# A change to a kernel

A Trainium2 kernel in Tile. Each change is traced through the code before it is run; then its result is given, and at the end why.

## The inputs

From the reference program:

~~~python
D_MODEL = 1024
BATCH = 1
SEQ = 256
DEPTH = 2
GRID_W = 64
CTX_LEN = 256
N_EVEN = (DEPTH + 1) // 2
N_ODD = DEPTH // 2
HEAD_DIM = 64
MIX_WIDTH = D_MODEL
HALF_MIX = MIX_WIDTH // 2
Q_BLOCK = 128
ROPE_THETA = 10000.0
EPS = 1e-6
N_MOD = 6
LRU_WIDTH = HALF_MIX
LRU_BLOCKS = LRU_WIDTH // HEAD_DIM
LRU_BLOCK_SIZE = LRU_WIDTH // LRU_BLOCKS
LRU_CONV = 4
LRU_C = 8.0
GQA_Q_HEADS = HALF_MIX // HEAD_DIM
GQA_KV_HEADS = 2
AB_IN = 2 * LRU_WIDTH + (GQA_Q_HEADS + 2 * GQA_KV_HEADS) * HEAD_DIM
HY_WIDTH = HALF_MIX
HY_ORDER = 2
HY_CONV = 3
HY_BANDS = 16
HY_POS_DIM = 1 + 2 * HY_BANDS
HY_FILTER_HIDDEN = 64
HY_TARGET = 1e-2
HY_FAST_PCT = 0.3
HY_SLOW_PCT = 1.5
HY_MIN_DECAY = math.log(HY_TARGET) / HY_SLOW_PCT
HY_MAX_DECAY = math.log(HY_TARGET) / HY_FAST_PCT
HY_SHIFT = 0.05
MLA_HEADS = HALF_MIX // HEAD_DIM
MLA_Q_RANK = D_MODEL // 4
MLA_KV_RANK = D_MODEL // 8
MLA_NOPE = HEAD_DIM
MLA_ROPE = HEAD_DIM // 2
MLA_V = HEAD_DIM
MLA_QK = MLA_NOPE + MLA_ROPE
D_FF = 2816
~~~

The reference program's inputs, by name, type and shape:

~~~text
x: float32 [1, 256, 1024]
c: float32 [1, 1024]
ctx: float32 [1, 256, 1024]
c_ctx: float32 [1024]
mod_w: float32 [2, 1024, 6144]
mod_b: float32 [2, 6144]
norm1_g: float32 [2, 1024]
norm2_g: float32 [2, 1024]
ab_w_in: float32 [1, 1024, 1792]
ab_w_out: float32 [1, 1024, 1024]
lru_conv_w: float32 [1, 4, 512]
lru_conv_b: float32 [1, 512]
lru_w_a: float32 [1, 2, 8, 64, 64]
lru_b_a: float32 [1, 2, 8, 64]
lru_w_x: float32 [1, 2, 8, 64, 64]
lru_b_x: float32 [1, 2, 8, 64]
lru_lambda: float32 [1, 2, 512]
gqa_q_norm: float32 [1, 64]
gqa_k_norm: float32 [1, 64]
ffn_w1: float32 [1, 1024, 2816]
ffn_w3: float32 [1, 1024, 2816]
ffn_w2: float32 [1, 2816, 1024]
cd_w_in: float32 [1, 1024, 1952]
cd_w_out: float32 [1, 1024, 1024]
hy_conv_w: float32 [1, 3, 1536]
hy_conv_b: float32 [1, 1536]
hy_filt_w1: float32 [1, 33, 64]
hy_filt_b1: float32 [1, 64]
hy_filt_w2: float32 [1, 64, 64]
hy_filt_b2: float32 [1, 64]
hy_filt_w3: float32 [1, 64, 2048]
hy_sin_freq: float32 [1, 64]
hy_skip: float32 [1, 2, 512]
mla_q_a_norm: float32 [1, 256]
mla_q_b: float32 [1, 256, 768]
mla_kv_a_norm: float32 [1, 128]
mla_kv_b: float32 [1, 128, 1024]
mla_q_norm: float32 [1, 96]
mla_k_norm: float32 [1, 96]
moe_router: float32 [1, 1024, 8]
moe_w1: float32 [1, 8, 1024, 3584]
moe_w3: float32 [1, 8, 1024, 3584]
moe_w2: float32 [1, 8, 3584, 1024]
~~~

## The kernel

This version passes the check below. Parts that the changes do not touch are left out, as marked.

~~~python
import math
from contextlib import ExitStack
import numpy as np
import concourse.bass as bass
import concourse.tile as tile
from concourse import mybir
from concourse.masks import make_identity
F32 = mybir.dt.float32
F32R = mybir.dt.float32r
I32 = mybir.dt.int32
U32 = mybir.dt.uint32
AF = mybir.ActivationFunctionType
OP = mybir.AluOpType
# ... lines 14 to 16 left out
KD = 8
S = 256
T = 512
W = 2048
DFF = 2816
NE = 8
# ... lines 23 to 46 left out
def _packs():
    where, count = {}, {}
    for n, bl in BLOCKS.items():
        for e in range(NE if n[:3] == 'moe' else 1):
# ... lines 51 to 56 left out
def host_arrays(inp):
# ... lines 58 to 63 left out
    a['par'] = np.ascontiguousarray(np.concatenate([g[n].reshape(-1, 128) for n, _ in _COLS], 0).T)
# ... lines 65 to 84 left out
    for (n, cols), m in COUNT.items():
        a[f'{n}_{cols}'] = np.empty((m * 128, cols), f)
    for (n, e, c0, w, k0, k1), ((_, cols), i) in WHERE.items():
        src = (g[n][0][e] if n[:3] == 'moe' else g[n][0])[k0 * 128:k1 * 128, c0:c0 + w]
        a[f'{n}_{cols}'][i * 128:(i + 1) * 128].reshape(128, k1 - k0, w)[:] = src.reshape(k1 - k0, 128, w).transpose(1, 0, 2)
# ... lines 90 to 97 left out
    cm, sm = angles(32)
    rope = np.concatenate([cg, sg, cm, sm], 1).astype(f)
    a['rope'] = np.ascontiguousarray(rope.reshape(2, 128, 96).transpose(1, 0, 2)).reshape(128, 192)
    t = np.arange(S, dtype=f)[:, None]
    tn = t / f(S - 1)
    bands = np.linspace(1e-4, 15, 16, dtype=f)
    ang = (f(2.0 * math.pi) * t * bands / f(S)).astype(f)
    z = np.concatenate([tn, np.cos(ang), -np.sin(ang)], -1).astype(f)
    zt = np.zeros((64, S), f)
    zt[:33] = z.T
    a['zt'] = zt
    dl = np.abs(np.linspace(math.log(1e-2) / 1.5, math.log(1e-2) / 0.3, 512, dtype=f))
    a['win'] = (np.exp(-tn * dl) + f(0.05)).astype(f)
    th = 2.0 * math.pi * (np.arange(S)[None, :] + 0.5) / 512.0 * np.arange(S)[:, None]
    c, s = np.cos(th).astype(f), np.sin(th).astype(f)
    a['dft'] = np.stack([m.reshape(2, 128, S).transpose(1, 0, 2) for m in (c, s, c.T, s.T)], 1).reshape(128, 2048).copy()
    return a
def program(tc, a, out):
    nc = tc.nc
    V, A, P, TE = nc.vector, nc.scalar, nc.gpsimd, nc.tensor
    uid = [0]
    def nm(s):
        uid[0] += 1
        return f"{s}_{uid[0]}"
    ctx = ExitStack()
    top = ctx.enter_context(tc.tile_pool(name="top", bufs=1))
    wp = ctx.enter_context(tc.tile_pool(name="wp", bufs=1))
    nw = ctx.enter_context(tc.tile_pool(name="nw", bufs=2))
    ps = ctx.enter_context(tc.tile_pool(name="ps", bufs=1, space=PSUM))
# ... lines 127 to 133 stand in the diff
        return ps.tile([128, 2, 512], F32, name=nm("p2"), tag="s2", bufs=2)
    class Halves:
        def __init__(self, tiles, rows, c):
            self.rows = -(-rows // len(tiles))
# ... lines 138 to 143 stand in the diff
            self.done = 0
        def want(self, src, n, split=True, shape=None):
            self.todo.append((src, n, split, shape))
        def pair(self, n):
            return [[wp.tile([128, W // 2], F32R, name=nm(tag), tag=tag, bufs=2 * NH) for _ in range(n)] for tag in ("whi", "wlo")]
        def load(self, r):
            src, n, split, shape = self.todo[self.pos[0]]
            src = src() if callable(src) else src
            if len(r.shape) == 3:
                nc.sync.dma_start(r, src.rearrange("p (j c) -> p j c", c=S))
            elif self.pos[0] >= len(self.todo) - TAIL[0]:
                v, w = [x.rearrange("p (j c) -> p j c", j=shape[0]) for x in (r[:, :n], src)]
                for j in range(shape[0]):
                    nc.sync.dma_start(v[:, j], w[:, j])
            else:
                nc.sync.dma_start(r[:, :n], src)
            self.raw[self.pos[0]] = r
            self.pos[0] += 1
        def load_to(self, j):
            while self.pos[0] <= min(j, len(self.todo) - 1) and self.slots is None:
                self.load(wp.tile([128, W], F32, name=nm("raw"), tag="raw", bufs=NR))
        def fill(self):
            self.lows()
            while self.slots and self.pos[0] < len(self.todo):
                make, held, until = self.slots[0]
                if until is not None and self.pos[0] > until:
                    self.slots.pop(0)
                elif held >= self.pos[1] or (held >= self.done and not self.todo[held][2]):
                    return
                else:
                    self.slots.pop(0)
                    self.slots.append([make, self.pos[0], until])
                    self.load(make())
        def split_to(self, j, lows=True):
            while self.pos[1] <= min(j, len(self.todo) - 1):
                i = self.pos[1]
                self.load_to(i)
                self.fill()
                src, n, split, shape = self.todo[i]
                r = self.raw.pop(i)
                if split:
                    hn = n // min(shape[0], 2)
                    hi, lo = self.other.pop(i, lambda: self.pair(n // hn))()
                    def part(x, a, b):
                        return x[:, a:b] if len(x.shape) == 2 else x[:, a // S:b // S, :]
                    def like(x):
                        return x if len(r.shape) == 2 else x.rearrange("p (j c) -> p j c", c=S)
                    m = TAIL[1].get(len(self.todo) - i, 1)
                    for q in [(a, b) for b in range(m) for a in range(n // hn)]:
                        a, b = q[1] * hn // m, (q[1] + 1) * hn // m
                        h, l = [like(x[q[0]][:, a:b]) for x in (hi, lo)]
                        c = part(r, q[0] * hn + a, q[0] * hn + b)
                        x = A.activation(h, c, AF.Copy)
                        if self.pin:
                            tc.keep_in_program_order(x)
                        self.rest.append((l, c, h, P if (len(self.todo) - i, q[0] + 2 * q[1]) in TAIL[2] else self.low))
                    self.parts[i] = (hi, lo)
                else:
                    self.parts[i] = r
                self.pos[1] += 1
            if lows:
                self.lows()
        def lows(self):
            for l, r, h, low in self.rest:
                x = low.tensor_tensor(l, r, h.bitcast(F32), op=OP.subtract)
                if self.pin:
                    tc.keep_in_program_order(x)
            self.rest = []
        def take(self, la=None):
            la = LA if la is None else la
            i = self.pos[2]
            self.pos[2] += 1
            self.split_to(i + la)
            self.load_to(i + la + NR)
# ... lines 218 to 223 stand in the diff
    ws = Stream()
    want, take, load_to = ws.want, ws.take, ws.load_to
    def colblk(w, c0, n, k0=0, k1=8, e=0):
        (_, cols), i = WHERE[w, e, c0, n, k0, k1]
        return a[f'{w}_{cols}'][i * 128:(i + 1) * 128, :], cols, True, (k1 - k0, n)
    want(a['dft'], W, True, (8, 256))
    FLOW0 = 't + x0 dc t kv t t t t w0 x1 g0 t g1 k e1 t q0 e0 w1 r0 s0 q1 t s1 t B0 t t g3 g2 n0 + n1 F F F G2 L L V F t L V e2 F L V e3 V G3 F r2 L F F V L L L V s2 t F o0 s3 - gl V F L V V t F o1 F L V o2 t F L L V o3 t F t V t t F L L F L V V V t L V'.split()
    seen = set()
    for x in FLOW0:
        b = {'x0': 0, 'x1': 256, 'kv': 1536, 'q0': 1024, 'q1': 1280, 'G0': 512, 'G1': 512, 'G2': 768, 'G3': 768, 'B0': 512, 'B1': 768}.get(x)
        if b is not None and b not in seen:
            seen.add(b)
            want(*colblk('ab_w_in', b, 256))
    for c0 in range(0, 1024, 256):
        want(*colblk('ab_w_out', c0, 256))
    for m0, mn in FFN_PARTS:
        for b in range(mn // 2):
            want(*colblk('ffn_w1', (m0 + 2 * b) * 128, 256))
            want(*colblk('ffn_w3', (m0 + 2 * b) * 128, 256))
        for c0 in range(0, 1024, 256):
            want(*colblk('ffn_w2', c0, 256, m0, m0 + mn))
    for k0 in (0, 4):
        want(*colblk('cd_w_in', 1536, 416, k0, k0 + 4))
    FLOW = '+ l0 t t h0 h1 l1 t h2 l2 t h3 l3 Q2 h4 U Q3 h5 K0 K1 t t t K2 h6 K3 h7 t h8 h9 P h10 t h11 t t t D c a c c a a a c c a c c a a a a c c'.split()
    seen = set()
    for x in FLOW:
        b = x if x[0] != 'h' else f'h{int(x[1:]) // 2}'
        b = b[0] if b[0] in 'QKD' else b
        if b in seen:
            continue
        seen.add(b)
        if b[0] == 'h':
            want(*colblk('cd_w_in', 256 * int(b[1:]), 256))
        elif b == 'Q':
            want(*colblk('mla_q_b', 0, 768, 0, 2))
        elif b == 'K':
            want(*colblk('mla_kv_b', 0, 1024, 0, 1))
        elif b == 'D':
# ... lines 262 to 270 stand in the diff
                for fs in ([(0, 1), (2, 3), (4, 5), (6,)] if small else [(f,) for f in range(7)])]
    moe_w = {n: a[f'{n}_{W}'].rearrange("(e b p) c -> e b p c", e=NE, p=128) for n in ('moe_w1', 'moe_w3', 'moe_w2')}
    def moe_entries(st, units, static):
        def block(n, x, b, small, shape):
            def src():
                if x in static:
                    return moe_w[n][static[x], b]
                return moe_w[n][bass.ds(which[x], 1), b].rearrange("o p c -> (o p) c")
            st.want(src, W, not small, shape)
        for n in range(len(units) + 1):
            if n < len(units):
                x, small, fs = units[n][:3]
                for w in ('moe_w1', 'moe_w3'):
                    for k in range(2):
                        for f in fs:
                            block(w, x, 2 * f + k, small, (4, 512))
            if n:
                x, small, fs = units[n - 1][:3]
                for f in fs:
                    for k in range(2):
                        block('moe_w2', x, 2 * f + k, small, (2, 1024))
    UNITS = units_of(SEQ)
    moe_entries(ws, UNITS, {0: 0})
    par = top.tile([128, NCOL], F32, name="par")
    nc.sync.dma_start(par, a['par'])
    hx = ExitStack()
    mq = hx.enter_context(tc.tile_pool(name="mq", bufs=1))
    hp = hx.enter_context(tc.tile_pool(name="hp", bufs=8))
    fp = ExitStack()
    fpool = fp.enter_context(tc.tile_pool(name="fpool", bufs=1))
# ... lines 301 to 315 left out
    P.memset(ones, 1.0)
    epsb = top.tile([128, 1], F32, name="epsb")
    P.memset(epsb, EPS)
    sc = nw.tile([128, KD, 32], F32, name="sc", tag="sc", bufs=1)
    P.memset(sc, 0.0)
    A.activation(sc[:, :, 0], col('c', 0, 8), AF.Silu)
    A.activation(sc[:, :, 1], col('c_ctx', 0, 8), AF.Silu)
    modc = top.tile([128, 2, 2, 48], F32, name="modc")
    stg = nw.tile([128, 256], F32, name="stg", tag="stg", bufs=1)
# ... lines 325 to 338 left out
    def mod_load(j):
        while mst[0] <= min(j, mst[3] - 1):
            l, g, k = mods[mst[0]]
            pool, tag, b, half = (rings[mst[0] % len(rings)] + (0,))[:4]
            if half:
                if half == 1:
                    mwide[0] = pool.tile([128, W], F32, name=nm("rm"), tag=tag, bufs=b)
                r = mwide[0][:, (half - 1) * 1024:half * 1024]
# ... lines 347 to 351 left out
    def tick(n=1, end=True):
        for _ in range(n):
# ... lines 354 to 356 left out
            if k == 0:
                mst[2] = bank("t")
            r = mraw.pop(j)
            for i in range(4):
                TE.matmul(mst[2][32 * i:32 * i + 32, :256], sc[:, k, :], r[:, i * 256:(i + 1) * 256],
# ... lines 362 to 365 left out
    def tick_end():
        l, g, k = mods[mst[1] - 1]
        A.activation(stg, mst[2][:, :256], AF.Copy)
        q = mst[2][:, 256:]
        for b in range(2):
            TE.transpose(q[:, b * 128:(b + 1) * 128], stg[:, b * 128:(b + 1) * 128], ident)
# ... lines 372 to 382 left out
        return nw.tile([128, T], F32, name=nm("sa"), tag="sa", bufs=1)
    def norm_sq(sa, k, c0=0, c1=T):
        q = sa if k == 0 else nw.tile([128, T], F32, name=nm("sq"), tag="sq", bufs=3)
        A.activation(q[:, c0:c1], xT[:, k, c0:c1], AF.Square)
        if k:
            V.tensor_tensor(sa[:, c0:c1], sa[:, c0:c1], q[:, c0:c1], op=OP.add)
# ... lines 389 to 394 left out
    def rsqrt_dve(p, n, width):
# ... lines 396 to 398 left out
        V.tensor_scalar(y.bitcast(I32), x.bitcast(I32), -0.5, float(0x5f3759df), op0=OP.mult, op1=OP.add)
        for _ in range(3):
# ... lines 401 to 407 left out
    def busy(n, w, p):
        w = w.bitcast(F32)
        for _ in range(n // 3):
# ... lines 411 to 413 left out
    def norm_sums(sa):
        pc = bank()
        TE.matmul(pc, ones, sa, start=True, stop=True)
# ... lines 417 to 438 left out
    def hilo(hi, lo, src):
        A.activation(hi, src, AF.Copy)
        V.tensor_tensor(lo, src, hi.bitcast(F32), op=OP.subtract)
    def norm_apply(pb, l, n, k, hi, lo, s):
# ... lines 443 to 447 left out
        return lambda: V.scalar_tensor_tensor(lo, z, sh, hi.bitcast(F32), op0=OP.add, op1=OP.subtract)
# ... lines 449 to 455 left out
    def mm3(p, wh, wl, xh, xl, first, last):
        TE.matmul(p, wh, xh, start=first, stop=False)
        TE.matmul(p, wh, xl, start=False, stop=False)
        TE.matmul(p, wl, xh, start=False, stop=last)
# ... lines 460 to 464 left out
    rings[:] = [(fpool, "rm", 5)] * 5 + [(mq, "rm", 2)] * 2 + [(wp, "raw", NR, h) for h in (1, 2)] + [(wp, t, 2 * NH) for t in ("whi", "wlo") for _ in range(2)]
# ... lines 466 to 468 left out
    for hf in range(4):
        nc.sync.dma_start(xT[:, 2 * hf:2 * hf + 2], a['xt'][hf * 256:hf * 256 + 256].rearrange("(j p) t -> p j t", p=128))
# ... lines 471 to 475 left out
    def sin_layer(p, bcol):
# ... lines 477 to 480 left out
        V.tensor_scalar(n, n, 12582912.0, None, op0=OP.subtract)
        c1, c2 = 6.28125, 0.0019350051879882812
        c3 = 2.0 * math.pi - c1 - c2
        for c in (c1, c2, c3):
# ... lines 485 to 488 left out
    def filt(o):
# ... lines 490 to 496 left out
        P.memset(fil[0:1, 0, 1, :], 0.0)
# ... lines 498 to 501 left out
    def spectrum(o, im, fil):
        fh = fpool.tile([128, 2, 512], F32R, name=nm("fh"), tag="fh", bufs=2)
        fl = fpool.tile([128, 2, 512], F32R, name=nm("fl"), tag="fl", bufs=2)
        fs = fpool.tile([128, 2, 512], F32, name=nm("fs"), tag="fs", bufs=1)
        if im:
            V.tensor_tensor(fs, fil[:, :, 1, :], fil[:, :, 0, :], op=OP.subtract)
        else:
            (V if o else P).tensor_tensor(fs, fil[:, :, 1, :], fil[:, :, 0, :], op=OP.add)
        A.activation(fh, fs, AF.Copy)
        V.tensor_tensor(fl, fs, fh.bitcast(F32), op=OP.subtract)
# ... lines 512 to 525 left out
    def spectra0():
        for o in range(2):
            for im in range(2):
                for _ in spectrum(o, im, fils[o]):
# ... lines 530 to 533 left out
    BEGIN = 'M a t t b t t D A N t t t t s s s t t t s s B t s s t t s t t'.split()
    if BEGIN[0] == 'M':
        begin.enter_context(tc.manual_schedule(engines={mybir.EngineType.PE}))
    for x in BEGIN[1:]:
# ... lines 538 to 545 left out
        elif x in 'ab':
            p = bank()
# ... lines 548 to 564 left out
    for _ in quarters:
# ... lines 566 to 570 left out
    def cols_fm(evac, x, blocks=(0, 1)):
        for b in blocks:
            bh, bl = take()
            pp = [bank() for _ in range(2)]
# ... lines 575 to 585 left out
        V.tensor_tensor(e, lam, x, op=OP.min)
        A.activation(e, e, AF.Exp)
        V.tensor_scalar(s2, e, 2.0, None, op0=OP.add)
        V.reciprocal(r, s2)
        V.tensor_tensor(e, e, r, op=OP.mult)
        V.tensor_tensor(s2, e, e, op=OP.mult)
# ... lines 592 to 595 left out
        V.tensor_tensor(r, r, e, op=OP.mult)
        V.tensor_scalar(x, x, 0.0, None, op0=OP.max)
        V.scalar_tensor_tensor(nsp, r, 2.0, x, op0=OP.mult, op1=OP.add)
        V.tensor_scalar(nsp, nsp, 8.0, None, op0=OP.mult)
        V.tensor_scalar(nnsp, nsp, -1.0, None, op0=OP.mult)
    xr = mp.tile([128, 4, 2, 260], F32, name="xr", tag="xg")
    P.memset(xr[:, :, :, 0:2], 0.0)
    P.memset(xr[:, :, :, 258:260], 0.0)
# ... lines 604 to 624 left out
    def head_norm(p, nh, g):
# ... lines 626 to 638 left out
        for t in range(2, 4):
# ... lines 640 to 646 left out
            V.tensor_tensor(o1, o1, tm[0], op=OP.subtract)
# ... lines 648 to 651 left out
    def k_side(p):
        A.activation(vv, p[:, :, 128:], AF.Copy)
        kn = head_norm(p, 2, 64)
        for g in range(2):
            q = bank()
# ... lines 657 to 661 left out
    def q_side(p, b):
        qn = head_norm(p, 4, 0)
        for i in range(2):
            q = bank()
            for t in range(4):
                TE.transpose(q[:, t * 128:(t + 1) * 128], qn[t][:, 2 * i:2 * i + 2, :], ident)
            for s in range(2):
# ... lines 669 to 671 left out
                V.tensor_tensor(x[lo], q[hi], x[hi].bitcast(F32), op=OP.subtract)
# ... lines 673 to 681 left out
    def gates(m):
        for ty, dst in ((0, rr), (1, ii)):
            dst[m] = lw()
            for d in range(2):
                p = bank()
# ... lines 687 to 697 left out
        V.scalar_tensor_tensor(tt[m], a2, 1.0, tt[m], op0=OP.add, op1=OP.mult)
# ... lines 699 to 701 left out
    def scans(m):
        (P if m > 1 else V).tensor_tensor(ii[m], ii[m], tt[m], op=OP.mult)
        hf, hb = tt[m][:, 0, :], tt[m][:, 1, :]
        V.tensor_tensor_scan(hf, rr[m][:, 0, :], ii[m][:, 0, :], 0.0, op0=OP.mult, op1=OP.add)
        c0 = lambda t: t[m][:, 1, S - 1::-1]
        c1 = lambda t: t[m][:, 1, T - 1:S - 1:-1]
        V.tensor_tensor_scan(c0(tt), c0(rr), c0(ii), 0.0, op0=OP.mult, op1=OP.add)
        V.tensor_tensor_scan(c1(tt), c1(rr), c1(ii), hb[:, 0:1], op0=OP.mult, op1=OP.add)
        (P if m > 1 else V).tensor_tensor(u[:, m, :], hf, hb, op=OP.add)
# ... lines 711 to 716 left out
    def lru_out(m, gate):
        hf = u[:, m, :]
        P.tensor_tensor(hf, hf, gate[:, m, :], op=OP.mult)
        y[m] = (hp.tile([128, T], F32R, name=nm("hhi"), tag="hhi"), hp.tile([128, T], F32R, name=nm("hlo"), tag="hlo"))
        A.activation(y[m][0], hf, AF.Copy)
        P.tensor_tensor(y[m][1], hf, y[m][0].bitcast(F32), op=OP.subtract)
# ... lines 723 to 729 left out
    def gate_cols(m):
# ... lines 731 to 735 left out
        p = bank("t")
# ... lines 737 to 753 left out
        V.tensor_scalar(nmx, nmx, scale, None, op0=OP.mult)
# ... lines 755 to 761 left out
    def flip(pe, nk, pool):
        pt = pool()
        for s in range(2):
            p = bank()
# ... lines 766 to 777 left out
    def attention(its, keys, scores, scale, pool, last):
# ... lines 779 to 785 left out
        def values(n):
            po[0] = last(n, its[n], pt.pop(n), po[0])
        po = [None]
        def rest():
# ... lines 790 to 798 left out
        return front, turn, values, rest
    its = [(pr, qt) for pr in range(4) for qt in range(4)]
    keys0 = lambda qt: 2 if qt < 2 else 4
    def last0(n, i, pt, po):
        pr, qt = i
        if qt == 0:
            po = bank()
# ... lines 806 to 810 left out
    front, turn, values, _ = attention(its, keys0, scores, 0.125, w4, last0)
    pq, cnt = {}, {'F': 0, 'L': 0, 'V': 0}
    for x in FLOW0:
# ... lines 814 to 827 left out
        elif x in '+-':
            ws.low = P if x == '+' else V
# ... lines 830 to 879 left out
    ws.low = V
    pn = norm_begin()
    ws.other[ws.pos[2] + 5] = lambda: [[x[:, :1024], x[:, 1024:]] for x in [wide(t).rearrange("p a b -> p (a b)") for t in ("ah", "al")]]
# ... lines 883 to 897 left out
    first = [take(0), take(0)]
    h = []
    for m0, mn in FFN_PARTS:
        act = []
        for b in range(mn // 2):
            if m0 + b == 0:
                p1, p3 = [bank(), bank()], bank2()
                h.append(norm_pair(pb, 0, 1, 0))
                for k in range(KD):
                    if k + 1 < KD:
                        h.append(norm_pair(pb, 0, 1, k + 1))
                    for (bh, bl), pq in zip(first, (p1, (p3[:, 0, :], p3[:, 1, :]))):
# ... lines 910 to 912 left out
                ws.split_to(ws.pos[2])
                order.close()
            else:
                bh, bl = take()
                p1 = [bank(), bank()]
# ... lines 918 to 923 left out
            for m in range(2):
                c = slice(m * 128, m * 128 + 128)
                s = ap.tile([128, T], F32, name=nm("fs"), tag="fs", bufs=2)
# ... lines 927 to 938 left out
        for b in range(4):
            bh, bl = take()
            for m in range(2):
                c = slice(m * 128, m * 128 + 128)
                d = 2 * b + m
                p = bank()
# ... lines 945 to 963 left out
    hl_p = ctx.enter_context(tc.tile_pool(name="hl_p", bufs=1))
# ... lines 965 to 978 left out
    pz2 = [bank2() for _ in range(2)]
    pz = [pz2[t // 2][:, t % 2, :] for t in range(4)]
    norm_mix(0)
    for k in range(KD):
# ... lines 983 to 986 left out
        if k == 3:
            ws.split_to(ws.pos[2])
# ... lines 989 to 993 left out
    ws.split_to(ws.pos[2])
# ... lines 995 to 1014 left out
    def rotate(o1, o2, x1, x2, c1, s2, s1, c2, shape):
        tm = lp.tile([128, 2, 8, 16], F32, name=nm("tm"), tag="rt", bufs=1)
        ta, tb = [tm[:, i, :shape] if shape > 1 else tm[:, i, 0] for i in range(2)]
        V.tensor_tensor(ta, x2, s2, op=OP.mult)
        V.tensor_tensor(tb, x1, s1, op=OP.mult)
        V.tensor_tensor(o1, x1, c1, op=OP.mult)
        V.tensor_tensor(o2, x2, c2, op=OP.mult)
        V.tensor_tensor(o1, o1, ta, op=OP.subtract)
        V.tensor_tensor(o2, o2, tb, op=OP.add)
    def low(t):
# ... lines 1025 to 1043 left out
        pt = bank()
# ... lines 1045 to 1051 left out
    def heads_T(x, dst, t, g):
        for hf in range(2):
            p = bank()
            for i in range(4):
                TE.transpose(p[:96, i * 128:(i + 1) * 128], x[:, 4 * hf + i, :], ident)
            o = dst[:96, 4 * hf:4 * hf + 4, t * 128:(t + 1) * 128]
# ... lines 1058 to 1100 left out
    def hy(j):
# ... lines 1102 to 1105 left out
        p = bank()
# ... lines 1107 to 1112 left out
    def tok_major(x, evac):
        for t in range(2):
            p = bank()
# ... lines 1116 to 1119 left out
    def spectra(o, fc, u):
        hs = cp.tile([128, 2, 512], F32, name=nm("hs"), tag="zc", bufs=2)
        nc.gpsimd.dma_start(hs, hsd[:, o, :, fc])
        pr, pi = bank(), bank()
# ... lines 1124 to 1130 left out
        V.tensor_tensor(t1, t1, t2, op=OP.add)
        V.tensor_tensor(t3, pi, hs[:, 0, :], op=OP.mult)
        V.tensor_tensor(t4, pr, hs[:, 1, :], op=OP.mult)
        V.tensor_tensor(t3, t3, t4, op=OP.subtract)
# ... lines 1135 to 1141 left out
    def inverse(o, fc, res, yy):
        for q, (ph, pl) in enumerate(res):
            ih, il = dft[0][:, 4 + 2 * q + fc, :], dft[1][:, 4 + 2 * q + fc, :]
            first, last = fc == 0 and q == 0, fc == 1 and q == 1
            if o == 0:
                for t in range(2):
                    c = slice(t * 128, t * 128 + 128)
                    mm3(yy[:, t, :], ih[:, c], il[:, c], ph, pl, first, last)
            else:
                for m in range(4):
                    c = slice(m * 128, m * 128 + 128)
                    d = yy[:, m // 2, (m % 2) * S:(m % 2) * S + S]
                    st = first and m % 2 == 0
                    TE.matmul(d, ph[:, c], ih, start=st, stop=False, skip_group_check=True)
                    TE.matmul(d, ph[:, c], il, start=False, stop=False, skip_group_check=True)
                    TE.matmul(d, pl[:, c], ih, start=False, stop=last, skip_group_check=True)
# ... lines 1158 to 1187 left out
    def last1(n, i, pt, po):
        pr, qt = i
        if qt == 0:
            po = bank()
# ... lines 1192 to 1199 left out
    front, _, _, rest = attention(its, lambda qt: 4, scores1, 96.0 ** -0.5, w4, last1)
    first_u, fronts, dft, bw, attn = [], 0, [], {}, rest()
    for x in FLOW:
        k, n = x[0], int(x[1:] or 0)
        if x in '+-':
            ws.low = P if x == '+' else V
# ... lines 1206 to 1211 left out
        elif k == 'D':
# ... lines 1213 to 1215 left out
            V.tensor_tensor(dft[1], draw.rearrange("p (j c) -> p j c", j=8), dft[0].bitcast(F32), op=OP.subtract)
# ... lines 1217 to 1219 left out
        elif k == 'P':
# ... lines 1221 to 1232 left out
    for _ in hyc:
        pass
    cx.close()
    ws.low = V
    er = ctx.enter_context(tc.tile_pool(name="er", bufs=1, reuse_waits="tile", side="right"))
    n0 = ws.pos[2] + 4
    def slot_wp():
        return wp.tile([128, W], F32, name=nm("raw"), tag="raw", bufs=NR)
    def slot_ep():
        return er.tile([128, W], F32, name=nm("raw"), tag="raw", bufs=NE_)
    def spare(pool, tag):
        return lambda: pool.tile([128, W], F32, name=nm("raw"), tag=tag, bufs=1)
    ws.slots = ([[spare(hl_p, "r2"), -1, None]] + [[slot_ep, -1, None] for _ in range(NE_)] + [[spare(er, "y"), -1, n0 + LY]]
                + [[slot_wp, ws.pos[0] - i, None] for i in (2, 1)])
    ws.fill()
    for _ in attn:
        pass
    l1.close()
    ep = ctx.enter_context(tc.tile_pool(name="ep", bufs=1, reuse_waits="tile"))
    mod_ring([(ep, t, 1, h) for t in ("h20", "h21", "r0", "r1") for h in (1, 2)], 96)
    h2T = ep.tile([128, KD, S], F32, name="h2T", tag="xe")
    ws.slots[0:0] = [[lambda: xT[:, :, 0:S], -1, n0 + LA_]]
    ws.fill()
    pn = norm_begin()
    for b in range(4):
        bh, bl = take(1 if b < 3 else 0)
        for m in range(2):
            d = 2 * b + m
            p = bank()
            for k in range(KD):
                c = slice(m * 128, m * 128 + 128)
                mm3(p[:, :S], bh[:, k, c], bl[:, k, c], y[k][0], y[k][1], k == 0, k == KD - 1)
            if d < KD - 1:
                resid1(1, 0, d, p[:, :S], 0)
                norm_sq(pn, d, S, T)
        if b == 2:
            ws.low = P
            ws.split_to(n0)
            ws.low = V
            warm_sqrt()
        if b == 2:
            ws.pin = True
    ws.slots[0:0] = [[spare(p, t), -1, None] for p, t in ((hl_p, "hl0"), (hl_p, "hl1"), (ep, "r0"), (ep, "r1"))]
    ws.fill()
    order = ExitStack()
    order.enter_context(tc.manual_schedule(engines=ENGINES))
    T0, T1, T2, TL, T3, T4 = 0, 2, 2, (0, 2), 1, 1
    q = nw.tile([128, T], F32, name=nm("sq"), tag="sq", bufs=3)
    resid1(1, 0, KD - 1, p[:, :S], 0)
    A.activation(q[:, S:], xT[:, KD - 1, S:], AF.Square)
    tick(T0, False)
    pc = bank2()
    for x in (pn, q):
        for t in range(2):
            TE.matmul(pc[:, 0, t:t + 1], x[:, S + t * 128:S + (t + 1) * 128], ones[:, 0:1], start=x is pn and t == 0, stop=x is q,
                      skip_group_check=True)
    rs = rsqrt(pc[:, 0, :2], 2, D)
    tick(T1, False)
    pb = pc[:, 1, :S]
    for t in range(2):
        dg = nw.tile([128, 128], F32, name=nm("dg"), tag="dg")
# ... lines 1294 to 1300 stand in the diff
    iot, tri = cst[:, :128], cst[:, 128:256]
    P.iota(iot, pattern=[[1, 128]], base=0, channel_multiplier=0, allow_small_or_imprecise_dtypes=True)
    P.memset(tri, 1.0)
    P.affine_select(tri, tri, pattern=[[1, 128]], compare_op=OP.is_gt, fill=0.0, base=0, channel_multiplier=-1)
    def h2_low(t, j):
        c = slice(j * 512, (j + 1) * 512)
        V.tensor_tensor(h2[1][:, t, c], pt[t][:, j, :], h2[0][:, t, c].bitcast(F32), op=OP.subtract)
    pl = bank()
    pt = [bank2() for _ in range(2)]
    for k in range(KD):
        z = nw.tile([128, S], F32, name=nm("xn"), tag="xn", bufs=4)
        V.tensor_tensor(z, xT[:, k, S:], pb, op=OP.mult)
        g, sh = gm[:, 1, 1, 0, k:k + 1], modc[:, 1, 0, 24 + k:25 + k]
        if k % 2:
            V.tensor_scalar(h2T[:, k, :], z, g, sh, op0=OP.mult, op1=OP.add)
        else:
            A.activation(h2T[:, k, :], z, AF.Identity, scale=g, bias=sh)
        TE.matmul(pl[:8, :S], rt[:, k, :], h2T[:, k, :], start=k == 0, stop=k == KD - 1)
        if k in TL:
            tick(1, False)
        if k == 3:
            h2 = [ep.tile([128, 2, D], F32R, name=f"h2_{i}", tag=f"h2{i}") for i in range(2)]
        if k % 4 == 3:
            if k > 4:
                lgT = nw.tile([128, S], F32, name="lgT", tag="sa", bufs=1)
                A.activation(lgT[:8, :], pl[:8, :S], AF.Copy)
            for t in range(2):
                for i in range(4):
                    TE.transpose(pt[t][:, k // 4, i * 128:(i + 1) * 128], h2T[:, k - 3 + i, t * 128:(t + 1) * 128], ident)
# ... lines 1330 to 1337 left out
    busy(B4, ww, pw)
# ... lines 1339 to 1346 left out
    tr1 = [nw.tile([128, 128], F32R, name=nm("tr1"), tag="dg") for _ in range(2)]
    for x, y in zip(tr1, (tri, ones)):
        A.activation(x, y, AF.Copy)
    V.tensor_copy(lg, pl[:, S:S + 16].rearrange("p (t e) -> p t e", t=2))
    for t in range(2):
        V.max(mx8[:, t, :], lg[:, t, :])
        V.max_index(ix8[:, t, :], mx8[:, t, :], lg[:, t, :])
    V.tensor_copy(ixf, ix8[:, :, 0:2])
    V.tensor_tensor(oh, iot[:, None, None, :8].to_broadcast([128, 2, 2, 8]), ixf[:, :, :, None].to_broadcast([128, 2, 2, 8]),
                    op=OP.is_equal)
    V.tensor_tensor(msk, oh[:, :, 0, :], oh[:, :, 1, :], op=OP.add)
    pp = bank()
    TE.matmul(pp[:, 0:8], tr1[0], msk[:, 0, :], start=True, stop=True)
    TE.matmul(pp[:, 8:16], tr1[0], msk[:, 1, :], start=True, stop=False)
    TE.matmul(pp[:, 8:16], tr1[1], msk[:, 0, :], start=False, stop=True)
    slot = ep.tile([128, 2, 8], F32, name="slot")
    V.tensor_scalar(slot, msk.bitcast(F32), -1e4, 1e4, op0=OP.mult, op1=OP.add)
    V.tensor_tensor(slot, pp[:, :16].rearrange("p (t e) -> p t e", t=2), slot, op=OP.add)
    cntf = ep.tile([128, 1], F32, name="cntf")
    cnti = ep.tile([128, 1], I32, name="cnti")
    free = [256]
    def small_tile(*shape):
        n = math.prod(shape)
        free[0] += n
        x = cst[:, free[0] - n:free[0]]
        return x.rearrange("p (a b) -> p a b", b=shape[-1]) if len(shape) == 2 else x
    key, kx8, kif, lim = [small_tile(8) for i in range(4)]
    ki8, kii = small_tile(8).bitcast(U32), small_tile(8).bitcast(I32)
    perm, io64 = small_tile(8, 8), small_tile(2, 64)
# ... lines 1376 to 1384 stand in the diff
    def gates():
        TE.matmul(pp[:, 16:24], tr1[1], msk[:, 0, :], start=True, stop=False)
        TE.matmul(pp[:, 16:24], tr1[1], msk[:, 1, :], start=False, stop=True)
        V.tensor_tensor(g2[:, :, 0:1], mx8[:, :, 1:2], mx8[:, :, 0:1], op=OP.subtract)
        A.activation(g2[:, :, 1:2], g2[:, :, 0:1], AF.Exp)
        V.tensor_scalar(g2[:, :, 2:3], g2[:, :, 1:2], 1.0, None, op0=OP.add)
        V.reciprocal(g2[:, :, 2:3], g2[:, :, 2:3])
        V.tensor_tensor(g2[:, :, 3:4], g2[:, :, 1:2], g2[:, :, 2:3], op=OP.mult)
        V.tensor_tensor(oh, oh, g2[:, :, 2:4, None].to_broadcast([128, 2, 2, 8]), op=OP.mult)
        V.tensor_tensor(gt, oh[:, :, 0, :], oh[:, :, 1, :], op=OP.add)
        off = iot[:, :8]
        V.scalar_tensor_tensor(key, pp[:, 16:24], 8.0, off, op0=OP.mult, op1=OP.add)
        V.tensor_scalar(key[:, 0:1], key[:, 0:1], 1e6, None, op0=OP.add)
        V.max(kx8, key)
        V.max_index(ki8, kx8, key)
        V.tensor_copy(kif, ki8)
        V.tensor_copy(kii, kif)
        V.tensor_tensor(perm, off[:, None, :].to_broadcast([128, 8, 8]), kif[:, :, None].to_broadcast([128, 8, 8]), op=OP.is_equal)
        for src, dst in ((slot, slots), (gt, gts)):
            V.tensor_tensor(prod, src[:, :, None, :].to_broadcast([128, 2, 8, 8]), perm[:, None].to_broadcast([128, 2, 8, 8]), op=OP.mult)
            V.tensor_reduce(dst, prod, axis=AX.X, op=OP.add)
        V.tensor_tensor(key, kx8, lim, op=OP.subtract)
        V.tensor_reduce(cntf, key, axis=AX.X, op=OP.max)
        V.tensor_scalar(cntf, cntf, 0.0, None, op0=OP.max)
        V.tensor_copy(cnti, cntf)
    def acc(t, j):
        return xT[:, 4 * t + 2 * j:4 * t + 2 * j + 2, 0:S]
    def halves(x):
        return x.rearrange("p (a b) -> p a b", a=2)
    m5 = ep.tile([128, D], F32, name="m5", tag="m5")
    def sums():
        for t in range(2):
            for j in range(2):
                p = bank()
# ... lines 1419 to 1421 left out
    def gate_cols():
        for j in range(2):
            p = bank()
# ... lines 1425 to 1429 left out
    def moe(st, units, slots, main):
        xe_q, st_q, ys = {}, {}, {}
        order_of = [u for u in units if u[3]]
        after = {u[0]: v for u, v in zip(order_of, order_of[1:])}
        end = units[-1][0]
        def pick(x, small, slots):
            sel = nw.tile([128, 2, 128], F32, name=nm("sel"), tag="xn", bufs=4)
            for t in range(2):
                V.tensor_scalar(sel[:, t, :], io64.rearrange("p a b -> p (a b)") if small else iot, slots[:, t, x:x + 1], None, op0=OP.is_equal)
            selr = nw.tile([128, 2, 128], F32R, name=nm("selr"), tag="xn", bufs=4)
            A.activation(selr, sel, AF.Copy)
            st_q[x] = sel, selr
        def gather(x, small):
            sel, selr = st_q[x]
            if small:
                xe = ep.tile([128, KD, 64], F32, name=nm("xs"), tag="xe")
                p = bank()
                for k in range(KD):
                    for i in range(2):
                        for t in range(2):
                            TE.matmul(p[:, k * 64:k * 64 + 64], h2[i][:, t, k * 128:(k + 1) * 128], selr[:, t, :64],
                                      start=i == 0 and t == 0, stop=i == 1 and t == 1)
                A.activation(xe, p.rearrange("p (k s) -> p k s", k=KD), AF.Copy)
            else:
                xe = ep.tile([128, 2, KD, 128], F32R, name=nm("xe"), tag="xe")
                xe = [xe[:, 0], xe[:, 1]]
                for i in range(2):
                    p = bank2()
                    for k in range(KD):
                        for t in range(2):
                            TE.matmul(p[:, k // 4, (k % 4) * 128:(k % 4) * 128 + 128], h2[i][:, t, k * 128:(k + 1) * 128],
                                      selr[:, t, :], start=t == 0, stop=t == 1)
                    src = p.rearrange("p b (k s) -> p (b k) s", k=4)
                    (V.tensor_copy(xe[i], src) if x == 0 and i else A.activation(xe[i], src, AF.Copy))
            sT = nw.tile([128, 2, 128], F32 if small else F32R, name=nm("sT"), tag="stg" if small else "sc", bufs=1)
            p = bank()
            for t in range(2):
                TE.transpose(p[:, t * 128:(t + 1) * 128], sel[:, t, :], ident)
            A.activation(sT, p[:, :256].rearrange("p (t s) -> p t s", t=2), AF.Copy)
            xe_q[x], st_q[x] = xe, sT
# ... lines 1470 to 1475 stand in the diff
                n = 256 * len(fs)
                for hf in range(2):
# ... lines 1478 to 1486 stand in the diff
                bh, bl = st.take()
                xh, xl = [x[:, 4 * hf:4 * hf + 4, :] for x in xe_q[x]]
                for k in range(4):
                    TE.matmul(p, xh[:, k, :], bh[:, k, :], start=hf == 0 and k == 0, stop=False)
                    TE.matmul(p, xh[:, k, :], bl[:, k, :], start=False, stop=False)
                for k in range(4):
                    TE.matmul(p, xl[:, k, :], bh[:, k, :], start=False, stop=hf == 1 and k == 3)
            return p
        def tr(s, small, n):
            p = bank("t")
            for i in range(n):
                TE.transpose(p[:, i * 128:(i + 1) * 128], s[:, i * 128:(i + 1) * 128], ident)
            if small:
                at = ep.tile([128, 4, 128], F32, name=nm("ats"), tag="ath", bufs=1)
                A.activation(at[:, :n], p[:, :n * 128].rearrange("p (i s) -> p i s", i=n), AF.Copy)
                return at
            hi, lo = [ep.tile([128, 4, 128], F32R, name=nm(t), tag=t, bufs=1) for t in ("ath", "atl")]
            hilo(hi, lo, p.rearrange("p (i s) -> p i s", i=4))
            return hi, lo
        def down(x, small, fs, at, first, last):
            for hf in range(2 * len(fs)):
                if small:
                    w = st.take(0)
# ... lines 1510 to 1517 stand in the diff
                for i in range(2):
                    for j in range(2):
                        c = slice(j * 512, (j + 1) * 512)
                        mm3(ys[x][j], at[0][:, 2 * hf + i, :], at[1][:, 2 * hf + i, :], bh[:, i, c], bl[:, i, c],
                            first and hf == 0 and i == 0, last and hf == 1 and i == 1)
        def scatter(x, small, t, j):
            p = bank()
            if small:
                h = slice(64 * j, 64 * j + 64)
                TE.matmul(p, st_q[x][h, t, :], ys[x][h], start=True, stop=True)
            else:
                yh, yl = ys[x]
                TE.matmul(p, st_q[x][:, t, :], yh[:, j, :], start=True, stop=False)
                TE.matmul(p, st_q[x][:, t, :], yl[:, j, :], start=False, stop=True)
            V.scalar_tensor_tensor(acc(t, j), halves(p), (gt if main and x == 0 else gts)[:, t, x:x + 1], acc(t, j), op0=OP.mult, op1=OP.add)
            if x == end:
                nc.scalar.dma_start(halves(out[0, t * 128:(t + 1) * 128, j * 512:(j + 1) * 512]), acc(t, j))
        def evac(x, small):
            if small:
                z = nw.tile([128, T], F32, name=nm("zt"), tag="sq", bufs=3)
                for j in range(2):
                    h = slice(64 * j, 64 * j + 64)
                    V.tensor_tensor(z[h], ys[x][h], m5[h, j * 512:(j + 1) * 512], op=OP.mult)
                ys[x] = z
                return
            y = er.tile([128, 2, 2, 512], F32R, name=nm("y"), tag="y")
            yh, yl = y[:, 0], y[:, 1]
            for j in range(2):
                m = m5[:, j * 512:(j + 1) * 512]
                z = nw.tile([128, T], F32, name=nm("zt"), tag="sa", bufs=1)
                A.activation(z, ys[x][j], AF.Copy)
                P.tensor_tensor(z, z, m, op=OP.mult)
                hilo(yh[:, j, :], yl[:, j, :], z)
            ys[x] = (yh, yl)
        x0, small0 = units[0][:2]
        if not main:
            pick(x0, small0, slots)
            gather(x0, small0)
        else:
            for t in range(2):
                A.activation(h2[0][:, t, 512:], pt[t][:, 1, :], AF.Copy)
            pick(x0, small0, slot)
# ... lines 1560 to 1562 left out
            busy(B5, ww, pw)
            gather(x0, small0)
            ws.split_to(n0 + 1)
            gates()
            tick_end()
            order.close()
            ws.pin = False
        prev = None
        due = []
        for n in range(len(units) + 1):
            if n < len(units):
                x, small, fs, first, last = units[n]
                w = 256 * len(fs) if small else 512
                p1 = up(x, small, fs)
                s = nw.tile([128, 512], F32, name=nm("es"), tag="sq", bufs=3)
                A.activation(s[:, :w], p1[:, :w], AF.Silu)
            if n:
                at = tr(prev, units[n - 1][1], 2 * len(units[n - 1][2]) if units[n - 1][1] else 4)
            for _ in range(min(2 if n and units[n - 1][1] else 1, len(due))):
                scatter(*due.pop(0))
            if n < len(units):
                p3 = up(x, small, fs)
                V.tensor_tensor(s[:, :w], s[:, :w], p3[:, :w], op=OP.mult)
                if last and x in after:
                    gather(*after[x][:2])
            if n:
                px, psmall, pfs, pfirst, plast = units[n - 1]
                if pfirst:
                    p = bank2()
                    ys[px] = p[:, 0, :] if psmall else [p[:, 0, :], p[:, 1, :]]
                down(px, psmall, pfs, at, pfirst, plast)
                if plast:
# ... lines 1595 to 1605 stand in the diff
            prev = s if n < len(units) else None
        while due:
            scatter(*due.pop(0))
# ... lines 1609 to 1622 stand in the diff
    from concourse.bass_utils import run_bass_kernel_spmd
    nc = bacc.Bacc("TRN2", target_bir_lowering=False, num_devices=1)
    arrays, aps = {}, {}
    for n, x in host_arrays(inputs).items():
        arrays[f"in_{n}_dram"] = x
        aps[n] = nc.dram_tensor(f"in_{n}_dram", x.shape, mybir.dt.from_np(x.dtype), kind="ExternalInput").ap()
    out = nc.dram_tensor("out_0_dram", (1, S, D), F32, kind="ExternalOutput").ap()
    with tile.TileContext(nc, schedule_with_timeline_sim=True) as tc:
        program(tc, aps, out)
    r = run_bass_kernel_spmd(nc, [arrays], core_ids=[0])
    return r.results[0]["out_0_dram"]
~~~

## The check

Each version is built for the chip and then run in the instruction-level simulator with its race detector on. The run must end, and the outputs must be finite and agree with the reference within bounds. A version can fail by a data race, a semaphore race, a deadlock, NaN or inf, wrong values, a read of memory that it has not written, or a refusal by the build. The simulator fills memory that was never written with NaN and refuses most reads of bytes that still belong to an earlier tile. Tile gives a tile its slot at its first write; tiles of one tag take their slots in the order in which the code first writes them, while other ready work may be reordered; a deadlock over slots is found when the kernel is built.

## Change 1, to the kernel above

~~~diff
--- before.py
+++ after.py
@@ -127,7 +127,7 @@
     TAIL = (2, {1: 2, 2: 2}, {(1, 1), (2, 1), (3, 1), (4, 1)})
     NR, NH, LA = 2, 2, 1
     B4, B5 = 7, 3
-    LY, LA_, NE_ = 37, 40, 5
+    LY, LA_, NE_ = 83, 39, 5
     def bank(tag="m"):
         return ps.tile([128, 512], F32, name=nm("pm"), tag=tag, bufs=3 if tag == "m" else 1)
     def bank2():
@@ -138,6 +138,12 @@
             self.tiles = [t[:, :self.rows * c].rearrange("p (j c) -> p j c", j=self.rows) for t in tiles]
         def __getitem__(self, i):
             return self.tiles[i[1] // self.rows][i[0], i[1] % self.rows, i[2]]
+    class Strips:
+        def __init__(self, x, shape):
+            self.x, self.n = x, shape[1] // S
+        def __getitem__(self, i):
+            c0, c1, _ = i[2].indices(self.n * S)
+            return self.x[i[0], i[1] * self.n + c0 // S:i[1] * self.n + c1 // S, :]
     class Stream:
         def __init__(self):
             self.todo, self.raw, self.parts, self.pos, self.slots, self.rest, self.pin, self.other, self.low = [], {}, {}, [0, 0, 0], None, [], False, {}, V
@@ -218,6 +224,8 @@
             self.fill()
             src, n, split, shape = self.todo[i]
             p = self.parts.pop(i)
+            if not split and len(p.shape) == 3:
+                return Strips(p, shape)
             if not split:
                 return p[:, :n].rearrange("p (j c) -> p j c", j=shape[0]) if shape else p[:, :n]
             return tuple(Halves(t, *shape) for t in p)
@@ -262,9 +270,9 @@
             want(a['dft'], W, False)
     for c0 in range(0, 1024, 256):
         want(*colblk('cd_w_out', c0, 256))
-    CAP = (128, 64)
-    BIG = 4
-    SEQ = [(0, False), (4, True), (1, False), (5, True), (2, False), (6, True), (3, False), (7, True)]
+    BIG = 3
+    CAP = [64] + [128] * BIG + [64] * (7 - BIG)
+    SEQ = [(x, CAP[x] == 64) for x in (0, 1, 4, 2, 5, 3, 6, 7)]
     which = {}
     def units_of(seq):
         return [(x, small, fs, fs[0] == 0, fs[-1] == 6) for x, small in seq
@@ -1294,7 +1302,7 @@
         V.tensor_scalar(dg, ident, rs[:, t:t + 1], None, op0=OP.mult)
         TE.matmul(pb[:, t * 128:(t + 1) * 128], ones, dg, start=True, stop=True)
     tick(T2, False)
-    pw, ww = bank(), ws.parts[n0][0][0]
+    pw, ww = bank(), ws.parts[n0]
     rt = ep.tile([128, 8, 8], F32, name="rt")
     nc.gpsimd.dma_start(rt, a['router'].rearrange("p (k e) -> p k e", k=8))
     cst = nw.tile([128, NROW], F32, name="cst", tag="row", bufs=1)
@@ -1376,9 +1384,9 @@
     prod = small_tile(128).rearrange("p (a b c) -> p a b c", a=2, b=8)
     slots, gts = [small_tile(2, 8) for i in range(2)]
     P.iota(io64, pattern=[[0, 2], [1, 64]], base=0, channel_multiplier=0, allow_small_or_imprecise_dtypes=True)
-    P.memset(lim, 8.0 * CAP[1] + 7)
-    P.memset(lim[:, :BIG], 8.0 * CAP[0] + 7)
-    P.memset(lim[:, 0:1], 8.0 * CAP[0] + 1e6)
+    P.memset(lim, 8.0 * 64 + 7)
+    P.memset(lim[:, 1:BIG + 1], 8.0 * 128 + 7)
+    P.memset(lim[:, 0:1], 8.0 * 64 + 1e6)
     def which_experts(columns):
         for x in columns:
             which[x] = nc.sync.value_load(kii[0:1, x:x + 1], min_val=0, max_val=NE - 1)
@@ -1470,6 +1478,8 @@
         def used():
             st.done = st.pos[2]
             st.fill()
+        def mm64(o, x, w, start, stop):
+            TE.matmul(o if len(w.shape) == 2 else o.rearrange("p (a b) -> p a b", b=S), x, w, start=start, stop=stop)
         def up(x, small, fs):
             p = bank()
             if small:
@@ -1478,9 +1488,9 @@
                     w = [st.take(0) for _ in fs]
                     for k in range(4):
                         for j in range(2):
-                            TE.matmul(p[64 * j:64 * j + 64, :n], xe_q[x][:, 4 * hf + k, :],
-                                      w[j][:, k, :] if len(fs) > 1 else w[0][:, k, j * 256:j * 256 + 256],
-                                      start=hf == 0 and k == 0, stop=hf == 1 and k == 3)
+                            mm64(p[64 * j:64 * j + 64, :n], xe_q[x][:, 4 * hf + k, :],
+                                 w[j][:, k, :] if len(fs) > 1 else w[0][:, k, j * 256:j * 256 + 256],
+                                 hf == 0 and k == 0, hf == 1 and k == 3)
                     used()
                 return p
             for hf in range(2):
@@ -1510,8 +1520,8 @@
                     for i in range(2):
                         half, c = (hf // 2, 2 * (hf % 2) + i) if len(fs) > 1 else (hf, i)
                         for j in range(2):
-                            TE.matmul(ys[x][64 * j:64 * j + 64], at[:, c, 64 * half:64 * half + 64], w[:, i, j * 512:(j + 1) * 512],
-                                      start=first and hf == 0 and i == 0, stop=last and hf == 2 * len(fs) - 1 and i == 1)
+                            mm64(ys[x][64 * j:64 * j + 64], at[:, c, 64 * half:64 * half + 64], w[:, i, j * 512:(j + 1) * 512],
+                                 first and hf == 0 and i == 0, last and hf == 2 * len(fs) - 1 and i == 1)
                     used()
                     continue
                 bh, bl = st.take()
@@ -1595,11 +1605,10 @@
                     evac(px, psmall)
                     due += [(px, psmall, t, j) for t in range(2) for j in range(2)]
                 if main and px == 0:
-                    if pfs[0] == 1:
+                    if pfs[0] == 0:
                         gate_cols()
-                    if pfs[0] == 2:
                         which_experts(range(1, NE))
-                    if pfs[0] == 5:
+                    if pfs[0] == 4:
                         sums()
                 if (2 if psmall else 4) in pfs and px in after:
                     pick(*after[px][:2], slots)
@@ -1609,14 +1618,15 @@
     moe(ws, UNITS, slots, True)
     most = nc.values_load(cnti[0:1, 0:1], min_val=0, max_val=8 * S)
     with tc.If(most > 0):
-        V.tensor_scalar(slots[:, :, :BIG], slots[:, :, :BIG], float(CAP[0]), None, op0=OP.subtract)
-        V.tensor_scalar(slots[:, :, BIG:], slots[:, :, BIG:], float(CAP[1]), None, op0=OP.subtract)
-        st = Stream()
-        rest = units_of([(x, False) for x in range(NE)])
-        moe_entries(st, rest, {0: 0})
-        st.slots = [[slot_wp, -1, None] for _ in range(NR)] + [[slot_ep, -1, None] for _ in range(NE_)]
-        st.fill()
-        moe(st, rest, slots, False)
+        for columns, gone in ((range(NE), CAP), ([0], [128])):
+            for x in columns:
+                V.tensor_scalar(slots[:, :, x:x + 1], slots[:, :, x:x + 1], float(gone[x]), None, op0=OP.subtract)
+            st = Stream()
+            rest = units_of([(x, False) for x in columns])
+            moe_entries(st, rest, {0: 0})
+            st.slots = [[slot_wp, -1, None] for _ in range(NR)] + [[slot_ep, -1, None] for _ in range(NE_)]
+            st.fill()
+            moe(st, rest, slots, False)
     ctx.close()
 def kernel(**inputs):
     import concourse.bacc as bacc
~~~

### Trace

**Step 1. Inventory, in diff order.**
- Constants: `LY` 37→83, `LA_` 40→39. They bound the "y" slot and the `xT[:, :, 0:S]` slot.
- `Strips`: an indexing view over a 3-D `[128, 8, 256]` raw tile.
- `take`: returns `Strips` for an unsplit 3-D part.
- `BIG` 4→3, `CAP` becomes a list of 8, and `SEQ` makes expert 0 small and first.
- `ww`: a whole raw tile instead of a hi half.
- `lim`: per-column limits 519, 1031 and, for column 0, 512+1e6.
- `mm64` with the matmuls of small `up` and `down`: reshapes the PSUM output for 3-D weights.
- `gate_cols`, `which_experts` and `sums` are triggered at `pfs[0]` 0, 0 and 4.
- Fallback: two passes, all experts and then expert 0 again.
- By consequence: the first `pick`, `gather` and `evac` of expert 0 take their small branches.

**Step 2. Stream indices relative to n0.** Expert 0 has units (0,1), (2,3), (4,5), (6,).
- Unit 0: up 0-7.
- Unit 1: up 8-15, then down of unit 0, 16-19.
- Unit 2: up 20-27, down 28-31.
- Unit 3: up 32-35, down 36-39.
- Expert 1, f0: up 40-43, then expert 0's last down, 44-45. Each later f adds six, so f6 ends at 81.
- Expert 4's first up is 82-89, and expert 1's last down is 90-91.

**Step 3. Is xT overwritten while it still holds weights?** Its last permitted entry is 39. `sums()` now runs when `pfs[0] == 4`, after the down of 36-39, and `used()` has then set `done` to 40. The `xT` slot is dropped once `self.pos[0] > until`. Entry 39 is read before the accumulators are written, so this closes.

**Step 4. The "y" slot.** Its last permitted entry is 83. The first big `evac` allocates `er.tile(... tag="y")` after 91 has been taken, and 83 is consumed in expert 4's first `up` before that. No cycle arises here.

**Step 5. Are the registers loaded in time?** Entries from 40 on need `which[1]`. The queue holds about 14 slots: r2, five er, y, two wp, xT, hl0, hl1, r0, r1. When unit 0's down finishes, `done` is 20, so at most about entry 34 has been loaded. `which_experts` runs next, ahead of any use.

**Step 6. `Strips`.** For shape `(4, 512)`, n = 2. `[:, k, :]` gives strips 2k to 2k+2, shape `[128, 2, 256]`, and the output `[64, 512]` becomes `[64, 2, 256]`. With one f, `j*256:j*256+256` gives one strip against `[64, 1, 256]`. For `(2, 1024)`, n = 4, and j = 1 gives strips 4i+2 to 4i+4. The DMA wrote flat column j*256+c into strip j, so the values agree. Each output stays within one 2 KiB bank.

**Step 7. `ww`.** `ws.parts[n0]` must exist: `ws.split_to(n0)` stores it. The first `ws.fill()` has eight unheld or wide slots ahead of xT, so n0 should land in a 2-D tile of 2048 columns. The part stays in `parts` until it is taken. The body of `busy` is left out; its old operand was 1024 columns wide, so the width grows.

**Step 8. Capacities.** A count of 65 in column 1 of a 64-limit gives at least 520, above 519. Fallback coverage: expert 0 gets 64+128+128 ≥ 256, and each big expert 128+128. For a 64-capacity expert, four nonzero experts share at most 512 assignments at its rank or above, so at most 128 each, against 192. The arithmetic holds.

**Step 9. PSUM in the small first gather.** `pw`, `pl` and `pp` fill tag "m". `pl` is finished after the copy to `lg`, and `pw` after `busy(B5, ww, pw)`. That leaves two slots for the gather's two `bank()` tiles, while `pp` stays alive for `gates()`. This is adequate.

**Step 10. SBUF tags in the first gather.** The decisive line is `sT = nw.tile([128, 2, 128], ..., tag="stg" if small else "sc", bufs=1)`. Previously the first `sT` took "sc", whose old tile is last read by the tick matmuls, already issued (`tick(1, False)` and the others). Now it takes "stg". Does "stg" have a live owner?

The owner is `stg = nw.tile([128, 256], F32, ..., tag="stg", bufs=1)`, allocated at the start. `tick_end` writes it again with `A.activation(stg, mst[2][:, :256], AF.Copy)` and reads it in two transposes. The ticks of this region pass `end=False`, so the final `tick_end()` comes explicitly, after the gather:
`gather(x0, small0)`, `ws.split_to(n0 + 1)`, `gates()`, `tick_end()`, `order.close()`.

**Step 11. Following the wait.** There is one slot for the tag. A tile is released only after all its accessors, and `stg`'s accessors include the write and the transposes in `tick_end`. So `A.activation(sT, ...)` cannot get its slot until those are done. It precedes `A.activation(stg, ...)` in code on ScalarE. The region lies under `tc.manual_schedule(engines=ENGINES)`, closed only after `tick_end()`. If ScalarE is in `ENGINES`, the first activation waits for a release behind the second, and the second waits behind the first: a closed cycle.

**Step 12. Can reordering escape it?** The definition of `ENGINES` is left out. If ScalarE were free, the `stg` copy could move ahead, since it needs only `mst[2]`. The transposes on TensorE do not need `sT`, so no cycle would remain. However, the beginning of the kernel names `{mybir.EngineType.PE}` explicitly for a PE-only region. This one uses a separate, plural name, and its ScalarE and VectorE work is interleaved by hand. Ordered ScalarE is the likelier reading.

**Step 13. Remaining places.** Small `evac` for expert 0 reads `m5`, which `gate_cols()` fills at unit 0, earlier. `sel` for the small case reads `io64`, whose `P.iota` precedes the pick. The fallback's second `moe` starts with a fresh `Stream`, and its output DMAs rewrite `out` in tracked order.

**Step 14. Weighing.** The index, bank and capacity changes close. The remaining fault is the "stg" slot: `sT` asks for it before the last use of its owner, in an ordered region. The forecast is a deadlock over slots, found when the kernel is built. The doubt is the unseen `ENGINES`.

Verdict before the run: it deadlocks (chance of passing: 17 in 100).

### Result

The version deadlocked.

~~~text
DeadlockException: Deadlock detected!
Tile sT_1130_7035 (needed by I-7039, InstActivation from kernel.py::1476) is waiting for a slot of tag 'stg' of pool 'nw' (bufs=1); all of that tag's slots are held by stg_98.
Tile raw_1159_7205 (needed by I-7206, InstDMACopy from kernel.py::165) is waiting for a slot of tag 'y' of pool 'er' (bufs=1); all of that tag's slots are held by raw_1140_7108.
Tile raw_1171_7308 (needed by I-7309, InstDMACopy from kernel.py::165) is waiting for a slot of tag 'raw' of pool 'wp' (bufs=2); all of that tag's slots are held by raw_1141_7119, raw_1143_7131.
Tile raw_1173_7320 (needed by I-7321, InstDMACopy from kernel.py::165) is waiting for a slot of tag 'r2' of pool 'hl_p' (bufs=1); all of that tag's slots are held by raw_1144_7133.
Tile pm_1148_7149 (needed by I-7150, InstMatmult from kernel.py::1508) is waiting for a slot of tag 't' of pool 'ps' (bufs=1); all of that tag's slots are held by pm_1108_6844.
Tile raw_1178_7340 (needed by I-7341, InstDMACopy from kernel.py::165) is waiting for a slot of tag 'hl0' of pool 'hl_p' (bufs=1); all of that tag's slots are held by raw_1145_7143.
Tile raw_1179_7342 (needed by I-7343, InstDMACopy from kernel.py::165) is waiting for a slot of tag 'hl1' of pool 'hl_p' (bufs=1); all of that tag's slots are held by raw_1146_7145.
Tile raw_1156_7187 (needed by I-7188, InstDMACopy from kernel.py::165) is waiting for a slot of tag 'raw' of pool 'er' (bufs=5); all of that tag's slots are held by raw_1135_7091, raw_1136_7093, raw_1139_7106, raw_1153_7177, raw_1154_7179.
If the tiles on a line above must be live at the same time, raise bufs= for their tag or give some of them another tag.
  line 1640, in kernel: with tile.TileContext(nc, schedule_with_timeline_sim=True) as tc:
~~~

## Trying a fix

Steps 10 and 11 found this fault. The first line has sT_1130_7035, the `sT` activation I-7039 of expert 0's gather, waiting for the one 'stg' slot of 'nw', held by stg_98 until `tick_end()`. The 't' line's pm_1108_6844 is likely the `mst[2]` that `tick_end()` reads.

~~~diff
--- before.py
+++ after.py
@@ -1470,5 +1470,5 @@
                     src = p.rearrange("p b (k s) -> p (b k) s", k=4)
                     (V.tensor_copy(xe[i], src) if x == 0 and i else A.activation(xe[i], src, AF.Copy))
-            sT = nw.tile([128, 2, 128], F32 if small else F32R, name=nm("sT"), tag="stg" if small else "sc", bufs=1)
+            sT = nw.tile([128, 2, 128], F32 if small else F32R, name=nm("sT"), tag=("sc", "stg")[len(xe_q) % 2], bufs=1)
             p = bank()
             for t in range(2):
~~~

At the first gather `xe_q` is empty, so `sT` takes "sc", as in the passing version; expert 1 takes "stg" after `tick_end()`. Alternation also separates experts 6 and 7, both small, and the fallback's neighbours. All three shapes hold 256 four-byte elements, so space is unchanged. An expert's tag returns two experts later, after its scatters. The remaining risk is a hidden fault in the weight slots or in the width that `busy` reads; it looks smaller. Chance of passing: 77 in 100.

The patched version passed the check.

The build and the check pass, so the closed wait on "stg" is cured; the patched version was not run on a chip. The patch takes back no part of the change. No run tested the alternation for later experts alone. The kernel before the change passed with every fallback `sT` on "sc", so separating neighbours there was not needed to pass. No further place to mend shows in the printed code.

## Why change 1 failed

The rule comes from the code: a tag with `bufs=1` can pass to a new tile only if every access of the old one can finish without that tile's first write.

Before the change `SEQ` began with `(0, False)`, so the first `sT` took "sc". The printed readers of `sc` there are the tick matmuls, which stand earlier. The first small gather, expert 4's, came after `tick_end()`.

On a chip. The build stops while the instructions are being ordered, so no program exists and nothing reaches a chip.

On a chip. The build stops while the instructions are being ordered, so no program exists and nothing reaches a chip.

The trace in hindsight. Steps 10 and 11 decided it, and they hold.

Step 7 is false in "eight unheld or wide slots ahead of xT". At the first `ws.fill()` there are seven unheld slots (r2, five er, y) and two held ones, nine in all, and the xT slot is later inserted in front. Its conclusion about `n0` survives.

Step 8 is false in "A count of 65 in column 1 of a 64-limit": `lim[:, 1:BIG + 1]` gives columns 1 to 3 the value 1031, and 519 belongs to columns 4 to 7.

Step 12 guessed at `ENGINES`, which is left out. The deadlock shows that no reordering escaped the cycle; that ScalarE is held in order is likely, not printed. The patched version leaves that region as it was and passes.

To carry over. When a change flips a flag that selects a tile's tag, check every tile that held that single slot before: each of its accesses must be able to finish without the new tile's first write. An access that stands later in the code cannot when a manual schedule holds it behind that write or when it depends on the new tile's data.
